# A change to a kernel

A Trainium2 kernel in raw Bass. Each change is traced through the code before it is run; then its result is given, and at the end why.

## The inputs

From the reference program:

~~~python
D_MODEL = 1024
BATCH = 1
SEQ = 256
DEPTH = 2
CHUNK = 64
Q_BLOCK = 128
CONV_DIM = D_MODEL // 2
CONV_WIDTH = 3
HG_HEADS = 4
HG_DK = 128
HG_DV = (D_MODEL // 2) // HG_HEADS
HG_FDIM = HG_HEADS * HG_DK
HG_WIDTH = HG_HEADS * HG_DV
SB_HEADS = 16
SB_HEAD_DIM = D_MODEL // SB_HEADS
SB_WIDTH = SB_HEADS * SB_HEAD_DIM
D_FF = 4 * D_MODEL
N_EVEN = (DEPTH + 1) // 2
N_ODD = DEPTH // 2
AB_IN = 3 * CONV_DIM + 2 * HG_FDIM + 2 * HG_WIDTH
AB_MIX = CONV_DIM + HG_WIDTH
AB_SPLITS = [CONV_DIM, 2 * CONV_DIM, 3 * CONV_DIM,
             3 * CONV_DIM + HG_FDIM, 3 * CONV_DIM + 2 * HG_FDIM,
             3 * CONV_DIM + 2 * HG_FDIM + HG_WIDTH]
EPS = 1e-6
SSM_GROUP = 16
N_GROUPS = D_MODEL // SSM_GROUP
SSM_STATE = 64
N_HEADS = 16
HEAD_DIM = D_MODEL // N_HEADS
ATTN_DIM = N_HEADS * HEAD_DIM
D_FF_2 = 4 * D_MODEL
N_A_LAYERS = DEPTH // 2
N_B_LAYERS = DEPTH - N_A_LAYERS
RMS_EPS = 1e-6
DT_MIN = 1e-3
DT_MAX = 1e-1
_drawn_inputs = setup_inputs
def setup_inputs(seed=0):
    out = dict(first_inputs(seed))
    for name, value in second_inputs(seed + 1).items():
        if name != "x":
            out[name + "_2"] = value
    return out
def setup_inputs(seed=0):
    import zlib
    import numpy as np
    out = dict(_drawn_inputs(seed))
    spreads = {}
    factors = {'norm_mix': 4.422,
     'norm_mlp': 20.273,
     'hg_norm': 64.0,
     'lb_logits': 6.332,
     'q_norm': 200.0,
     'k_norm': 200.0,
     'mix_norm_2': 60.011,
     'ssm_log_dt_2': 27.096,
     'ssm_a_re_2': 64.0,
     'ssm_a_im_2': 24.896,
     'ssm_b_re_2': 36.504,
     'ssm_b_im_2': 34.632,
     'ssm_c_re_2': 35.336,
     'ssm_c_im_2': 35.848,
     'kv_norm_2': 57.532,
     'mlp_norm_2': 31.239,
     'w_qkv': 5.119,
     'w_out_c': 5.06,
     'b_f_2': 7.678}
    for name, (base, spread) in spreads.items():
        noise = np.random.default_rng([zlib.crc32(name.encode()), seed]).standard_normal(out[name].shape)
        drawn = base * np.exp(spread * noise) if base else spread * noise
        out[name] = __import__('jax').numpy.asarray(drawn.astype(out[name].dtype))
    for name, factor in factors.items():
        out[name] = (out[name] * factor).astype(out[name].dtype)
    return out
~~~

## The kernel

This version passes the check below. Parts that the changes do not touch are left out, as marked.

~~~python
from contextlib import ExitStack
import numpy as np
import concourse.bass as bass
from concourse import mybir
F32 = mybir.dt.float32
F32R = mybir.dt.float32r
I32 = mybir.dt.int32
ALU = mybir.AluOpType
ACT = mybir.ActivationFunctionType
AX = mybir.AxisListType
P = 128
D = 1024
S = 256
KT = D // P
FF = 4 * D
CW = 2 * P
NB = S // P
EPS = 1e-6
UNITS = 6 * D // P
START_GROUPS = 4
ADA_COLS = 7 * 512 + P
MLP_CHUNKS = FF // CW
HG_HEADS = 4
HEADS = 16
HD = D // HEADS
ARENA = 24576
GROUPS = 64
GC = 16
# ... lines 29 to 31 left out
W = P + S
# ... lines 33 to 40 left out
Q_IN, Q_V0, Q_OUT0, Q_MLP0 = 0, 12, 14, 18
Q_QK, Q_V1, Q_OUT1, Q_MLP1 = 50, 58, 62, 66
# ... lines 43 to 46 left out
MLP_AT = (Q_MLP0, Q_MLP1, Q_MLP2, Q_MLP3)
# ... lines 48 to 51 left out
    def mark(self, *key):
        self.n += 1
        self.table[(self.name,) + key] = self.n
        return self.sem, 1
    def at(self, *key):
        return self.sem, self.table.get((self.name,) + key, 1)
    def last(self):
        return self.sem, self.n
# ... lines 60 to 65 left out
def write(nc, p, out, table):
    ctx = ExitStack()
    with ctx:
        pe, vec, act, pool, sp = nc.tensor, nc.vector, nc.scalar, nc.gpsimd, nc.sync
# ... lines 70 to 87 left out
        ident = sb("ident", [P, P])
        ones = sb("ones", [P, P])
        ones_h = sb("ones_h", [P, P])
        blk = sb("ones_blk", [P, P])
        eps16 = sb("eps_16th", [P, 1])
        eps = sb("eps", [P, 1])
        one = sb("one", [P, 1])
        halfpi = sb("halfpi", [P, 1])
        jt = sb("rotate", [P, P])
        rstd = sb("rstd", [P, S])
        gain = sb("gain", [P, KT])
        small = sb("small", [P, 64])
        arena = sb("arena", [P, ARENA])
# ... lines 101 to 103 left out
        ah = sb("mlp_hi", [P, 2 * S], F32R)
        al = sb("mlp_lo", [P, 2 * S], F32R)
        ptile = sb("params", [P, sum(w for _, w in PARAM_COLS)])
        PS = ctx.enter_context(nc.psum_tensor("PS", [P, 4096], F32))
        act_y = act_a
        par = {}
# ... lines 110 to 113 left out
        def bank(b, n=512):
            return PS[:, b * 512:b * 512 + n]
# ... lines 116 to 128 left out
        pool_step = signal("gpsimd_step")
        w_lo = signal("w_lo_ready")
        vec_mod = signal("modulation_ready")
        vec_norm = signal("vector_norm_step")
        vec_out = signal("vector_evacuated")
        vec_mlp = signal("vector_mlp_step")
        vec_mix = signal("vector_mixer_step")
        w_hi = signal("w_hi_ready")
        act_norm = signal("scalar_norm_step")
        ada_row = signal("ada_rows_copied")
        act_out = signal("scalar_evacuated")
        act_mlp = signal("scalar_mlp_step")
        act_mix = signal("scalar_mixer_step")
        w_used = signal("w_used")
# ... lines 143 to 146 left out
        pe_mix = signal("tensor_mixer_step")
# ... lines 148 to 151 left out
        u1, vt1, work1 = carve(16 * S, NB * D, ARENA - 16 * S - NB * D)
        qk1 = u1.rearrange("p (m t) -> p m t", m=16)
        vt1 = vt1.rearrange("p (b n) -> p b n", b=NB)
# ... lines 155 to 159 left out
        masks = [arena[:, ARENA - 1024 + n * P:ARENA - 1024 + (n + 1) * P] for n in range(8)]
# ... lines 161 to 205 left out
            pool.tensor_copy(masks[7], ident[:]).then_inc(*pool_step.mark("masks"))
# ... lines 207 to 225 left out
        def pe_group(g, row_bank=7):
            if g >= START_GROUPS + 1:
                pe.wait_ge(*ada_row.at(g - 1))
            for kh in range(2):
                t, here, n = ada_slot(g, kh)
                t = t.rearrange("p (a k n) -> p a k n", a=4, k=4)
                pe.wait_ge(here, 16 * n)
                for k in range(4):
                    for a in range(4):
                        m = pe.matmul(PS[32 * a:32 * a + 32, row_bank * 512:row_bank * 512 + P],
                                      cpad[:, 4 * kh + k, :], t[:, a, k, :], start=kh == 0 and k == 0,
                                      stop=kh == 1 and k == 3, skip_group_check=True, tile_position=(0, 32 * a))
                m.then_inc(*ada_read.mark(2 * (g - START_GROUPS) + kh))
        def act_rows(g, row_bank=7):
            act.wait_ge(*ada_read.at(2 * (g - START_GROUPS) + 1))
            if g >= 4:
                act.wait_ge(*ada_col.at(g - 4))
            act.activation(ada_rows[:, g % 4, :], bank(row_bank, P), ACT.Copy).then_inc(*ada_row.mark(g))
        def pe_columns(g, at=ADA_COLS):
            pe.wait_ge(*ada_row.at(g))
            pe.matmul(PS[:, at + 4 * g:at + 4 * g + 4], ada_rows[:, g % 4, :], ident[:, 0:97:32],
                      start=True, stop=True, skip_group_check=True).then_inc(*ada_col.mark(g))
        def vec_mod_add(a0, a1, at=ADA_COLS):
            vec.wait_ge(*ada_col.at(a1 // 4 - 1))
            vec.tensor_tensor(mod[:, a0:a1], PS[:, at + a0:at + a1], par["ada_b"][:, a0:a1],
                              ALU.add).then_inc(*vec_mod.mark(a1))
            vec.wait_ge(*vec_mod.last())
# ... lines 253 to 271 left out
        def pe_up(q, o_of, token_major=False, wide=False, first=None, apart=False, norm=None, free=False):
# ... lines 273 to 314 left out
        def half_bank(q, b=0):
            return lambda t: PS[:, (b + q % 2) * 512 + t * S:(b + q % 2) * 512 + (t + 1) * S]
        def pe_gemm(q0, n, evacuated, token_major=False, first=None, norm=None, after=None, free=False,
                    banks=None):
            for i in range(n):
# ... lines 320 to 322 left out
                pe_up(q, (banks or half_bank)(q), token_major, first=first if i == 0 else None,
                      norm=norm if i == 0 else None, free=free and i == n - 1)
                if after is not None and i in after:
                    after[i]()
        def act_copies(q0, n, dst, token_major=False, scale=None, before_last=None):
# ... lines 328 to 341 left out
        def vec_scaled(q0, n, dst, scale=None, before=None, after=None, b=0):
            for i in range(n):
# ... lines 344 to 347 left out
                vec.wait_ge(*w_used.at(q))
                o, z = dst[:, 2 * i:2 * i + 2, :], bank(b + q % 2).rearrange("p (a t) -> p a t", a=2)
                if scale is None:
                    m = vec.tensor_tensor(o, z, rstd2, ALU.mult)
                else:
                    m = vec.scalar_tensor_tensor(o, z, scale, rstd2, ALU.mult, ALU.mult)
# ... lines 354 to 363 stand in the diff
                for t in range(2):
                    tile = 2 * i + t
                    c = gate[:, tile:tile + 1] if gate is not None else one[:]
                    vec.scalar_tensor_tensor(x[:, tile, :], bank(q % 2)[:, t * S:(t + 1) * S], c,
                                             x[:, tile, :], ALU.mult, ALU.add).then_inc(
# ... lines 369 to 378 stand in the diff
            for k in range(KT):
                act_tile_hi(j, k, g, q0 + n - 1)
            for k in range(KT - per, KT):
                act_tile_square(j, k)
# ... lines 383 to 419 left out
        def split_of(j):
            return lambda k: act_norm.at(j, "hi", k), lambda k: vec_norm.at(j, "lo", k)
# ... lines 422 to 472 left out
        def pe_mlp(l, j, groups=None, between=None):
# ... lines 474 to 485 left out
            def down(q, c):
# ... lines 487 to 503 left out
                for i, (w, a) in enumerate(((wh, ah), (wh, al), (wl, ah))):
                    pe.wait_ge(*(act_mlp.at(l, c, "hi"), vec_mlp.at(l, c, "lo"), w_lo.at(q, 0))[i])
                    for kk in range(2):
# ... lines 507 to 510 left out
                        for n in range(KT):
                            m = pe.matmul(PS[:, n * S:(n + 1) * S], w[:, kk, n * P:(n + 1) * P],
                                          a[:, kk * S:(kk + 1) * S],
                                          start=c == 0 and kk == 0 and n % 2 == 0 and i == 0, stop=False,
                                          skip_group_check=True)
                m.then_inc(*w_used.mark(q))
            if l < 2:
                pe.wait_ge(*vec_norm.at(j, "shift lo"))
            up(q0, 0)
            for c in range(MLP_CHUNKS):
# ... lines 521 to 531 stand in the diff
            q0 = MLP_AT[l]
            def square(c):
                act.wait_ge(*vec_mlp.at(l, c, "evacuated"))
                if l < 2:
# ... lines 536 to 539 left out
                    act.wait_ge(*act_mlp.last())
# ... lines 541 to 549 left out
            for c in range(MLP_CHUNKS - 1):
# ... lines 551 to 553 left out
                if between is not None:
                    act_prep(q + 2)
                    square(c + 1)
# ... lines 557 to 564 stand in the diff
            split(MLP_CHUNKS - 1, q - 1)
            if q + 1 < TOTAL:
                act_prep(q + 1)
        def vec_mlp_program(l, j, between=None):
            q0 = MLP_AT[l]
            a2 = act_a[:].rearrange("p (a t) -> p a t", a=2)
            def evacuate(q, c):
                vec.wait_ge(*w_used.at(q))
# ... lines 573 to 602 left out
        def vec_mlp_end(l, j, gate, g=None):
# ... lines 604 to 737 left out
            def settle():
                vec.wait_ge(*vec_mix.last())
# ... lines 740 to 758 left out
        def vec_mixer0():
            lb, oml = small[:, 16:20], small[:, 20:24]
            def settle():
                vec.wait_ge(*vec_mix.last())
# ... lines 763 to 849 left out
            vec.wait_ge(*act_mix.at("hgrn root"))
            vec.reciprocal(kl[:, 0:S], kl[:, 0:S]).then_inc(*vec_mix.mark("hgrn rstd"))
            for h in range(HG_HEADS):
                vec.wait_ge(*pe_mix.at("hgrn spread", h))
                vec.tensor_tensor(heads(y_)[:, h, :], heads(y_)[:, h, :], hgrn_spread(h), ALU.mult).then_inc(
                    *vec_mix.mark("hgrn y", 4 + h))
            for m in range(4, 8):
# ... lines 857 to 877 stand in the diff
                act_prep(q + 1)
# ... lines 879 to 884 stand in the diff
                        act_wait_free(q, k)
                        act.activation(hh[:, k, :], xn[:, k, :], ACT.Identity, bias=shift[:, k:k + 1]).then_inc(
                            *act_norm.mark(2, "hi in full", k))
                if i < 8:
                    act.wait_ge(*vec_out.at(q))
# ... lines 890 to 905 stand in the diff
                        vec.scalar_tensor_tensor(hl[:, k, :], xn[:, k, :], shift[:, k:k + 1],
                                                 hh[:, k, :].bitcast(F32), ALU.add, ALU.subtract).then_inc(
                            *vec_norm.mark(2, "lo in full", k))
                if i < 8:
                    vec.wait_ge(*w_used.at(q))
                    b = qkv_bank(i, 0) + S
# ... lines 912 to 921 stand in the diff
            pe.matmul(o, vt[:, 0, h * HD:(h + 1) * HD], w_s0, start=True, stop=False, skip_group_check=True)
# ... lines 923 to 929 stand in the diff
            vec.wait_ge(*act_mix.at(name, "hi", pr))
# ... lines 931 to 1065 stand in the diff
            return t.rearrange("p (g c) -> p g c", g=GROUPS)
        def gic(t):
            return t.rearrange("p (g i c) -> p g i c", g=GROUPS, i=TAPS)
        to_out, toep, to_state = [arena[:, n * 8192:(n + 1) * 8192] for n in range(3)]
# ... lines 1070 to 1075 left out
        prod = adaf[:, 3072:4096]
        taps = prod
# ... lines 1078 to 1084 stand in the diff
        def act_ssm_steps():
            act.wait_ge(ssm_here, 48)
            act.activation(dt, ldt, ACT.Exp).then_inc(*act_mix.mark("ssm dt"))
        def act_ssm_rotations():
# ... lines 1089 to 1094 left out
        def vec_ssm_angles():
# ... lines 1096 to 1111 left out
            for part in (PI_A, PI_B, PI_C):
                vec.wait_ge(*vec_mix.last())
                vec.scalar_tensor_tensor(th, rn, -part, th, ALU.mult, ALU.add).then_inc(*vec_mix.mark())
            vec.wait_ge(*vec_mix.last())
# ... lines 1116 to 1118 left out
        def pool_settle():
            pool.wait_ge(*pool_step.last())
        def pool_inputs_to_states():
# ... lines 1122 to 1128 stand in the diff
            pool.memset(powr[0], 1.0)
            pool.memset(powi[0], 0.0).then_inc(*pool_step.mark())
# ... lines 1131 to 1156 left out
        TABLE_STEPS = 56
        def vec_table(n):
# ... lines 1159 to 1190 left out
            elif part == 0:
                vec.tensor_tensor(gic(to_out)[:, :, i, :], gc(cs), wide(powr[i + 1]), ALU.mult).then_inc(
                    *vec_mix.mark("table", n))
            elif part == 1:
                o = gic(to_out)[:, :, 7, :] if i < 7 else gc(csw)
                vec.tensor_tensor(o, gc(csw), wide(powi[i + 1]), ALU.mult).then_inc(*vec_mix.mark("table", n))
            else:
                o = gic(to_out)[:, :, 7, :] if i < 7 else gc(csw)
# ... lines 1199 to 1209 stand in the diff
                for n in range(8 * (c - 8), 8 * (c - 7)):
                    if n % 4 == 0 and c == 9:
                        pe.wait_ge(*act_mix.at("ssm taps", n // 4 - 2))
                    for a in range(4):
                        g = 4 * n + a
                        o = (6 + n // 4 % 2) * 512 + n % 4 * P
                        m = pe.matmul(PS[32 * a:32 * a + 32, o:o + P], xa_flat[:, g * GC:g * GC + 32],
                                      to_state[:, g * P:(g + 1) * P], start=True, stop=True, skip_group_check=True,
                                      tile_position=(0, 32 * a))
# ... lines 1219 to 1226 left out
            if 10 <= c <= 13:
                for n in range(4 * (c - 10), 4 * (c - 9)):
# ... lines 1229 to 1231 left out
                    else:
                        pe.wait_ge(*act_mix.at("ssm turned", n - 2))
                    for g in range(4):
                        m = pe.transpose(PS[:, b * 512 + g * P:b * 512 + (g + 1) * P],
# ... lines 1236 to 1241 stand in the diff
                    if c == 9:
                        act.wait_ge(*pe_mix.at("ssm taps", b - 2))
                    act.activation(tap_rows[:, b % 2 * 512:b % 2 * 512 + 512], bank(6 + b % 2), ACT.Copy).then_inc(
                        *act_mix.mark("ssm tap rows", b))
# ... lines 1246 to 1255 left out
        def pool_ssm_toeplitz():
# ... lines 1257 to 1261 left out
            for i in range(TAPS - 1):
                rows = (i + 1) * GC
# ... lines 1264 to 1406 left out
            def settle():
                vec.wait_ge(*vec_mix.last())
# ... lines 1409 to 1493 left out
        later, st = work2[:, 5 * W:5 * W + P], work2[:, 5 * W + P:5 * W + P + 32]
# ... lines 1495 to 1532 left out
            def settle():
                vec.wait_ge(*vec_mix.last())
# ... lines 1535 to 1562 left out
            def scores(h):
                po, pr = HD * (h % 2), h // 2
                if h >= 2:
                    pe.wait_ge(*act_mix.at("fox exp", h - 2))
                z = bank(h % 2)
                for c, w, b in ((0, P, 0), (P, S, 1)):
                    zb = z[:, c:c + w]
                    pe.matmul(zb, qk2[po:po + HD, pr, b * P:(b + 1) * P], qk2[po:po + HD, 8 + pr, 0:w],
                              start=True, stop=False, skip_group_check=True)
                    pe.matmul(zb, f_parts[po:po + 48, b * P:(b + 1) * P],
                              f_sel[po:po + 48, h:h + 1].to_broadcast([48, w]),
                              start=False, stop=False, skip_group_check=True)
                    pe.matmul(zb, f_sel[po:po + 48, 16 + h:17 + h].to_broadcast([48, P]), f_parts[po:po + 48, 0:w],
                              start=False, stop=False, skip_group_check=True)
                    m = pe.matmul(z[:, c + w - P:c + w], ident[:], later, start=False, stop=True,
                                  skip_group_check=True)
                m.then_inc(*pe_mix.mark("fox scores", h))
            def turned(h):
                wb = bank(2 + h % 2)
                pe.wait_ge(*vec_mix.at("fox scaled", h))
                if h >= 2:
                    pe.wait_ge(*act_mix.at("fox turned", h - 2))
                for c in (0, P, S):
                    m = pe.transpose(wb[:, c:c + P], we[h % 3][:, c:c + P], ident[:])
                m.then_inc(*pe_mix.mark("fox turned", h))
            def values(h):
                if h % 2 == 0 and h >= 4:
                    pe.wait_ge(*vec_mix.at("fox", "lo", h // 2 - 2))
                pe.wait_ge(*act_mix.at("fox turned", h))
                pe_attend_out("fox", h, fwt[h % 2][:, 0:S], fwt[h % 2][:, S:W], vt2)
# ... lines 1593 to 1685 left out
        gate1b, gate2b = mod[:, UNITS + 16:UNITS + 24], mod[:, UNITS + 40:UNITS + 48]
        SHIFTS = {1: mod[:, 24:32], 2: mod[:, UNITS:UNITS + 8], 3: mod[:, UNITS + 24:UNITS + 32]}
        NORMS = {1: gain, 2: gain, 3: gain,
# ... lines 1689 to 1696 left out
                w_here[q % 2], 16)
# ... lines 1698 to 1705 stand in the diff
                    sync_weights(g // 2)
# ... lines 1707 to 1719 left out
        def scalar_program():
# ... lines 1721 to 1735 left out
            act_mixer0()
# ... lines 1737 to 1752 stand in the diff
            act_ssm()
            act_glu()
            act_mlp_program(2, 5)
# ... lines 1756 to 1775 left out
        def vector_program():
# ... lines 1777 to 1792 left out
            vec_mod_add(16, 40)
            vec_gain(1, par["norm_mlp"][:, 0:KT], mod[:, 32:40])
# ... lines 1795 to 1809 stand in the diff
            vec_full(4, NORMS[4])
            vec_ssm()
            vec_glu(5, NORMS[5])
# ... lines 1813 to 1825 left out
        def tensor_program():
# ... lines 1827 to 1829 left out
            for g in range(START_GROUPS):
                pe_group(g, 2 + g)
                if g:
                    pe_columns(g - 1)
            pe_columns(START_GROUPS - 1)
# ... lines 1835 to 1844 stand in the diff
            pe_ssm()
            pe_gemm(Q_GLU, 8, vec_out.at, free=True, banks=lambda q: half_bank(q, 6),
                    first=(lambda k: act_mix.at("ssm hi", k), lambda k: vec_mix.at("ssm lo", k)))
# ... lines 1848 to 1892 left out
    both = lambda v: np.tile(v, 2)[:, None]
# ... lines 1894 to 1921 left out
~~~

## The check

Each version is built for the chip and then run in the instruction-level simulator with its race detector on. The run must end, and the outputs must be finite and agree with the reference within bounds. A version can fail by a data race, a semaphore race, a deadlock, NaN or inf, wrong values, a read of memory that it has not written, or a refusal by the build. The simulator fills memory that was never written with NaN and refuses most reads of bytes that still belong to an earlier tile. The race detector takes semaphore waits and drains, with what follows from them, as order. Queue order serves between TensorE's matmuls and transposes, except in the row-tile case below; on another engine it does not order a compute instruction's write after an earlier compute instruction's read, whatever the distance. It also counts as data races, when nothing orders them, two engines on one PSUM bank and 32-partition quadrant, reads included; two matmuls from different row tiles of one tiling mode into one bank and quadrant; and two Pool instructions in which different Q7 cores both read or both write the same 16 partitions, the cores being counted from each operand's start partition. A wait on an engine's compute instruction covers its earlier compute instructions. Most reads of SBUF or PSUM bytes last written under another tensor's name are refused, padding included.

## Change 1, to the kernel above

~~~diff
--- before.py
+++ after.py
@@ -354,10 +354,12 @@
                 m.then_inc(*vec_out.mark(q))
                 if after is not None and i in after:
                     after[i]()
-        def vec_residual(q0, j, gate, g):
+        def vec_residual(q0, j, gate, g, between=None):
             for i in range(4):
                 q = q0 + i
                 vec_prep(q + 1)
+                if between is not None and i in between:
+                    between[i]()
                 vec.wait_ge(*w_used.at(q))
                 if i == 3:
                     vec_tile_lo(j, 0, g)
@@ -369,10 +371,12 @@
                         *vec_norm.mark(j, "x", tile))
             for k in range(1, KT):
                 vec_tile_lo(j, k, g)
-        def act_residual(q0, j, g, n=4):
+        def act_residual(q0, j, g, n=4, between=None):
             per = KT // n
             for i in range(n):
                 act_prep(q0 + i + 1)
+                if between is not None and i in between:
+                    between[i]()
                 if i:
                     for k in range(per * (i - 1), per * i):
                         act_tile_square(j, k)
@@ -521,11 +525,10 @@
                 if c + 1 < MLP_CHUNKS:
                     up(q0 + 2 * c + 1, c + 1)
                 down(q0 + 2 * c + 2 if c + 1 < MLP_CHUNKS else q0 + 2 * c + 1, c)
-                if groups is not None and 1 <= c <= 14:
-                    if c % 2:
-                        pe_group(groups + c // 2)
-                    else:
-                        pe_columns(groups + c // 2 - 1)
+                if groups is not None and c - 1 in groups:
+                    pe_columns(groups[c - 1])
+                if groups is not None and c in groups:
+                    pe_group(groups[c])
                 if between is not None:
                     between(c)
         def act_mlp_program(l, j, groups=None, between=None):
@@ -557,8 +560,8 @@
                 else:
                     square(c + 1)
                     act_prep(q + 2)
-                if groups is not None and c % 2 and c <= 13:
-                    act_rows(groups + c // 2)
+                if groups is not None and c in groups:
+                    act_rows(groups[c])
                 if between is not None:
                     between(c)
             q = q0 + 2 * MLP_CHUNKS - 1
@@ -857,21 +860,63 @@
                 vec.wait_ge(*act_mix.at("hgrn hi", m))
                 vec.tensor_tensor(hl[:, m, :], heads(y_)[:, m - 4, :], hh[:, m, :].bitcast(F32),
                                   ALU.subtract).then_inc(*vec_mix.mark("hgrn lo", m))
+        MLP0_GROUPS = {1: 10, 3: 11, 5: 12, 7: 13, 9: 14, 11: 15, 12: 16, 13: 17}
+        QKV_GROUPS = {9: 18, 10: 19}
+        STICK_GROUPS = {0: 20, 2: 21, 4: 22, 6: 23}
         def qkv_bank(i, t):
             return (4 + 2 * (i % 2) + t) * 512
         def qkv_view(i):
+            if i >= 8:
+                return bank(4 + i % 2).rearrange("p (a n) -> p a n", a=2)
             return PS[:, 2048 + i % 2 * 1024:2048 + (i % 2 + 1) * 1024].rearrange("p (a n) -> p a n", a=2)[:, :, 0:S]
+        STRIPS_AT = {2: 0, 4: 1, 6: 2, 8: 3}
+        ROOT_AT = {3: 0, 5: 1, 7: 2, 9: 3}
+        RSTD_AT = {4: 0, 8: 1, 9: 2, 10: 3}
+        SPREAD_AT = {5: 0, 8: 1, 9: 2, 10: 3}
+        NORMED_AT = {6: 0, 9: 1, 10: 2, 11: 3}
+        def pair_of(n):
+            return qk1[:, 2 * n:2 * n + 2, :].rearrange("p m t -> p (m t)")
+        def head_sums(n):
+            return PS[:, 1024 + n * S:1024 + (n + 1) * S]
+        def pe_head_strips(n):
+            if n:
+                pe.wait_ge(*act_mix.at("stick root", n - 1))
+            for a in range(4):
+                pe.wait_ge(*act_mix.at("stick squares", 2 * n + a // 2))
+                m = pe.matmul(head_sums(n)[32 * a:32 * a + 32, :], blk[:, 0:P:4],
+                              head_sq[n % 2][:, a * S:(a + 1) * S], start=True, stop=True, skip_group_check=True,
+                              tile_position=(0, 32 * a))
+            m.then_inc(*pe_mix.mark("stick sums", n))
+        def pe_head_spread(n):
+            pe.wait_ge(*vec_mix.at("stick rstd", n))
+            if n:
+                pe.wait_ge(*vec_mix.at("stick qk normed", n - 1))
+            for a in (0, 2, 1, 3):
+                m = pe.matmul(PS[:, a * S:(a + 1) * S], half_heads[32 * a:32 * a + 32, :],
+                              head_rs[n][32 * a:32 * a + 32, :], start=True, stop=True, skip_group_check=True,
+                              tile_position=(32 * a, 0))
+            m.then_inc(*pe_mix.mark("stick spread", n))
         def pe_qkv():
             pe.wait_ge(*vec_norm.at(2, "shift lo"))
             for i in range(12):
                 q = Q_QK + i
                 if i >= 2:
                     pe.wait_ge(*act_out.at(q - 2))
-                width = S + 2 if i < 8 else S
-                pe_up(q, lambda t: PS[:, qkv_bank(i, t):qkv_bank(i, t) + width], i >= 8, i < 8,
-                      {0: split_of(2), 8: (lambda k: act_norm.at(2, "hi in full", k),
-                                           lambda k: vec_norm.at(2, "lo in full", k))}.get(i),
-                      True, 2 if i == 0 else None, i == 7)
+                if i < 8:
+                    pe_up(q, lambda t: PS[:, qkv_bank(i, t):qkv_bank(i, t) + S + 2], wide=True,
+                          first=None if i else split_of(2), apart=True, norm=None if i else 2, free=i == 7)
+                else:
+                    pe_up(q, half_bank(q, 4), True,
+                          first=(lambda k: act_norm.at(2, "hi in full", k),
+                                 lambda k: vec_norm.at(2, "lo in full", k)) if i == 8 else None)
+                if i in STRIPS_AT:
+                    pe_head_strips(STRIPS_AT[i])
+                if i in SPREAD_AT:
+                    pe_head_spread(SPREAD_AT[i])
+                if i - 1 in QKV_GROUPS:
+                    pe_columns(QKV_GROUPS[i - 1])
+                if i in QKV_GROUPS:
+                    pe_group(QKV_GROUPS[i])
         def act_qkv(shift):
             for i in range(12):
                 q = Q_QK + i
@@ -879,6 +924,16 @@
                 if i == 0:
                     act_part(2)
                     act_root(2)
+                if i == 1:
+                    act.wait_ge(*w_used.at(Q_QK - 1))
+                    act.wait_ge(*pool_step.at("stick mask"))
+                    act.activation(ah[:, 0:P], ident[:], ACT.Copy)
+                    act.activation(ah[:, P:S], mask_f, ACT.Copy).then_inc(*act_mix.mark("stick mask"))
+                if i in ROOT_AT:
+                    n = ROOT_AT[i]
+                    act.wait_ge(*pe_mix.at("stick sums", n))
+                    act.activation(head_rs[n], head_sums(n), ACT.Sqrt, bias=eps[:]).then_inc(
+                        *act_mix.mark("stick root", n))
                 if i == 7:
                     for k in range(KT):
                         act.wait_ge(*vec_norm.at(2, "normed", k))
@@ -890,16 +945,36 @@
                     for t in range(2):
                         o = qk1[:, 2 * i + t, :]
                         m = act.activation(o, o, ACT.Identity, bias=shift_out(i)[:, t:t + 1])
+                    m.then_inc(*act_out.mark(q))
+                    if i >= 4:
+                        act.wait_ge(*pe_mix.at("stick sums", i // 2 - 2))
+                    act.wait_ge(*act_out.at(q))
+                    act.activation(head_sq[i // 2 % 2][:, i % 2 * 512:i % 2 * 512 + 512], pair_of(i),
+                                   ACT.Square).then_inc(*act_mix.mark("stick squares", i))
                 else:
                     act.wait_ge(*w_used.at(q))
-                    m = act.activation(vt1[:, :, (i - 8) * CW:(i - 7) * CW], qkv_view(i), ACT.Copy)
-                m.then_inc(*act_out.mark(q))
+                    act.activation(vt1[:, :, (i - 8) * CW:(i - 7) * CW], qkv_view(i), ACT.Copy).then_inc(
+                        *act_out.mark(q))
+                if i in QKV_GROUPS:
+                    act_rows(QKV_GROUPS[i])
         def vec_qkv(g, shift):
+            def settle():
+                vec.wait_ge(*vec_mix.last())
             for i in range(12):
                 q = Q_QK + i
                 vec_prep(q + 1)
                 if i == 0:
                     vec_rstd(2)
+                if i == 2:
+                    front, back = small[:, 50:51], small[:, 51:52]
+                    vec.tensor_reduce(front, ident[:].rearrange("p (n a c) -> p n a c", n=4, a=2)[:, :, 0, :], AX.XY,
+                                      ALU.add).then_inc(*vec_mix.mark())
+                    settle()
+                    vec.tensor_scalar(back, front, -1.0, 1.0, ALU.mult, ALU.add).then_inc(*vec_mix.mark())
+                    settle()
+                    for c, ind in ((0, front), (64, back)):
+                        vec.tensor_scalar(half_heads[:, c:c + 64], ones[:, 0:64], ind, float(D // 16), ALU.mult,
+                                          ALU.mult).then_inc(*vec_mix.mark())
                 if i == 7:
                     for k in range(KT):
                         vec.wait_ge(*act_norm.at(2, "hi in full", k))
@@ -912,10 +987,41 @@
                     vec.tensor_copy(shift_out(i), PS[:, b:b + 513:512])
                     vec.tensor_tensor(qk1[:, 2 * i:2 * i + 2, :], qkv_view(i), rstd2, ALU.mult).then_inc(
                         *vec_out.mark(q))
+                if i in NORMED_AT:
+                    n = NORMED_AT[i]
+                    vec.wait_ge(*pe_mix.at("stick spread", n))
+                    for j in range(2):
+                        two = pair_of(2 * n + j)
+                        vec.scalar_tensor_tensor(two, two, par["q_norm"] if n < 2 else par["k_norm"], bank(j),
+                                                 ALU.mult, ALU.mult).then_inc(*vec_mix.mark("stick qk normed", n))
+                if i in RSTD_AT:
+                    n = RSTD_AT[i]
+                    vec.wait_ge(*act_mix.at("stick root", n))
+                    vec.reciprocal(head_rs[n], head_rs[n]).then_inc(*vec_mix.mark("stick rstd", n))
                 if i in (3, 4, 5, 6):
                     for k in (2 * i - 6, 2 * i - 5):
                         vec.scalar_tensor_tensor(xn[:, k, :], x[:, k, :], g[:, k:k + 1], rstd[:], ALU.mult,
                                                  ALU.mult).then_inc(*vec_norm.mark(2, "normed", k))
+        WA, WB = 6144, 16384
+        bt = [arena[:, WA + n * W:WA + (n + 1) * W] for n in range(4)]
+        om = [arena[:, WA + (4 + n) * W:WA + (5 + n) * W] for n in range(4)]
+        late = arena[:, WA + 8 * W:WA + 9 * W]
+        mask_f, half_heads = [arena[:, WA + 9 * W + n * P:WA + 9 * W + (n + 1) * P] for n in range(2)]
+        prs = [arena[:, WB + n * (W + 2):WB + (n + 1) * (W + 2)] for n in range(2)]
+        swt = [arena[:, WB + 800 + n * W:WB + 800 + (n + 1) * W] for n in range(4)]
+        head_rs = [arena[:, WB + 2400 + n * S:WB + 2400 + (n + 1) * S] for n in range(4)]
+        head_sq = [arena[:, 22528 + n * 1024:23552 + n * 1024] for n in range(2)]
+        def pe_pair_out(name, pr, wt, vt):
+            for b in range(NB):
+                for n in range(2):
+                    h = 2 * pr + n
+                    if b == 0:
+                        pe.wait_ge(*act_mix.at(name + " turned", h))
+                    o = PS[HD * n:HD * n + HD, (6 + pr % 2) * 512 + b * P:(6 + pr % 2) * 512 + S]
+                    w = wt[h % 4]
+                    m = pe.matmul(o, vt[:, b, h * HD:(h + 1) * HD], w[:, S:W] if b else w[:, 0:S], start=b == 0,
+                                  stop=b == 1, skip_group_check=True, tile_position=(0, HD * n))
+            m.then_inc(*pe_mix.mark(name, "out", pr))
         def pe_attend_out(name, h, w_s0, w_s1, vt):
             po, pr = HD * (h % 2), h // 2
             o = PS[po:po + HD, (6 + pr % 2) * 512:(6 + pr % 2) * 512 + S]
@@ -923,7 +1029,7 @@
             pe.matmul(o[:, P:S], vt[:, 1, h * HD:(h + 1) * HD], w_s1, start=False, stop=True,
                       skip_group_check=True).then_inc(*pe_mix.mark(name, "out", h))
         def act_pair_hi(name, pr):
-            act.wait_ge(*pe_mix.at(name, "out", 2 * pr + 1))
+            act.wait_ge(*pe_mix.at(name, "out", pr if name == "stick" else 2 * pr + 1))
             src = PS[:, (6 + pr % 2) * 512:(6 + pr % 2) * 512 + S]
             act.activation(hh[:, pr, :], src, ACT.Copy).then_inc(*act_mix.mark(name, "hi", pr))
         def vec_pair_lo(name, pr):
@@ -931,135 +1037,100 @@
             src = PS[:, (6 + pr % 2) * 512:(6 + pr % 2) * 512 + S]
             vec.tensor_tensor(hl[:, pr, :], src, hh[:, pr, :].bitcast(F32), ALU.subtract).then_inc(
                 *vec_mix.mark(name, "lo", pr))
-        bt = [work1[:, n * W:(n + 1) * W] for n in (0, 1, 2)]
-        om = [work1[:, n * W:(n + 1) * W] for n in (3, 4)]
-        ST0 = 5 * W
-        prs = [work1[:, ST0 + n * (W + 2):ST0 + (n + 1) * (W + 2)] for n in (0, 1)]
-        ST1 = ST0 + 2 * (W + 2)
-        swt = [work1[:, ST1 + n * W:ST1 + (n + 1) * W] for n in (0, 1)]
-        late, keep = rstd, work1[:, ST1 + 2 * W:ST1 + 3 * W]
-        sq2 = [work1[:, 0:512], work1[:, 512:1024]]
-        rs2 = [work1[:, 1024:1536], work1[:, 1536:2048]]
-        def pair_of(n):
-            return qk1[:, 2 * n:2 * n + 2, :].rearrange("p m t -> p (m t)")
         def pool_stick():
-            pool.wait_ge(*vec_mix.at("stick masks begun"))
-            pool.affine_select(out=late[:, P:S], in_=late[:, P:S], compare_op=ALU.is_ge, fill=0.0,
-                               base=0, pattern=[[1, P]], channel_multiplier=-1)
-            for c in (0, S):
-                m = pool.affine_select(out=keep[:, c:c + P], in_=keep[:, c:c + P], compare_op=ALU.is_ge,
-                                       fill=0.0, base=-1, pattern=[[1, P]], channel_multiplier=-1)
-            m.then_inc(*pool_step.mark("stick masks"))
+            pool.wait_ge(*vec_norm.at(2, "x", 0))
+            pool.memset(mask_f, -1e30).then_inc(*pool_step.mark())
+            pool.wait_ge(*pool_step.last())
+            pool.affine_select(out=mask_f, in_=mask_f, compare_op=ALU.is_ge, fill=0.0, base=0, pattern=[[1, P]],
+                               channel_multiplier=-1).then_inc(*pool_step.mark("stick mask"))
+        def diagonal(z):
+            return z.rearrange("p (a b) -> p a b", b=S)[:, :, 0:P]
         def pe_stick(side):
-            for n in range(8):
-                pe.wait_ge(*act_mix.at("stick squares", n))
-                if n >= 2:
-                    pe.wait_ge(*act_mix.at("stick root", n - 2))
-                pe.matmul(bank(2 + n % 2), blk[:], sq2[n % 2], start=True, stop=True).then_inc(
-                    *pe_mix.mark("stick sums", n))
-            pe.wait_ge(*vec_mix.at("stick qk normed", 7))
-            def scores(h):
-                n, po, pr = h % 2, HD * (h % 2), h // 2
-                if h >= 2:
-                    pe.wait_ge(*act_mix.at("stick om", h - 2))
-                else:
-                    pe.wait_ge(*act_mix.at("stick root", 7))
-                z = bank(n)
-                pe.matmul(z[:, 0:P], qk1[po:po + HD, pr, 0:P], qk1[po:po + HD, 8 + pr, 0:P], start=True,
-                          stop=True, skip_group_check=True)
-                pe.matmul(z[:, P:W], qk1[po:po + HD, pr, P:S], qk1[po:po + HD, 8 + pr, :], start=True,
-                          stop=True, skip_group_check=True).then_inc(*pe_mix.mark("stick scores", h))
-            def turned(h):
-                wb = bank(2 + h % 2)
-                pe.wait_ge(*vec_mix.at("stick weights", h))
-                if h >= 2:
-                    pe.wait_ge(*vec_mix.at("stick turned", h - 2))
-                for c in (0, P, S):
-                    m = pe.transpose(wb[:, c:c + P], bt[h % 3][:, c:c + P], ident[:])
-                m.then_inc(*pe_mix.mark("stick turned", h))
-            def values(h):
-                if h % 2 == 0 and h >= 4:
-                    pe.wait_ge(*vec_mix.at("stick", "lo", h // 2 - 2))
-                pe.wait_ge(*vec_mix.at("stick turned", h))
-                pe_attend_out("stick", h, swt[h % 2][:, 0:S], swt[h % 2][:, S:W], vt1)
-            for step in range(HEADS + 3):
-                if step < HEADS:
+            lower, later = ah[:, 0:P], ah[:, P:S].unsqueeze(1).to_broadcast([P, 2, P])
+            def scores(pr):
+                if pr == 0:
+                    pe.wait_ge(*vec_mix.at("stick qk normed", 3))
+                    pe.wait_ge(*act_mix.at("stick mask"))
+                for c, w, b in ((0, P, 0), (P, S, 1)):
+                    for n in range(2):
+                        if pr and c == 0:
+                            pe.wait_ge(*act_mix.at("stick om", 2 * pr - 2 + n))
+                        rows = slice(HD * n, HD * n + HD)
+                        pe.matmul(bank(n)[:, c:c + w], qk1[rows, pr, b * P:(b + 1) * P], qk1[rows, 8 + pr, 0:w],
+                                  start=c == 0, stop=False, skip_group_check=True)
+                for n in range(2):
+                    pe.matmul(diagonal(bank(n)), lower, later, start=False, stop=True,
+                              skip_group_check=True).then_inc(*pe_mix.mark("stick scores", 2 * pr + n))
+            def turned(pr):
+                for n in range(2):
+                    h = 2 * pr + n
+                    pe.wait_ge(*vec_mix.at("stick weights", h))
+                    if pr:
+                        pe.wait_ge(*act_mix.at("stick turned", h - 2))
+                    for c in (0, P, S):
+                        m = pe.transpose(bank(2 + n)[:, c:c + P], bt[h % 4][:, c:c + P], ident[:])
+                    m.then_inc(*pe_mix.mark("stick turned", h))
+            def values(pr):
+                if pr >= 2:
+                    pe.wait_ge(*vec_mix.at("stick", "lo", pr - 2))
+                pe_pair_out("stick", pr, swt, vt1)
+            for step in range(KT + 2):
+                if step < KT:
                     scores(step)
                 if step in side:
                     side[step]()
-                if 2 <= step <= HEADS + 1:
-                    turned(step - 2)
-                if step >= 3:
-                    values(step - 3)
+                if 1 <= step <= KT:
+                    turned(step - 1)
+                if step >= 2:
+                    values(step - 2)
         def act_stick(side):
-            act.wait_ge(*act_out.last())
-            for n in range(8):
-                if n >= 2:
-                    act.wait_ge(*pe_mix.at("stick sums", n - 2))
-                act.activation(sq2[n % 2], pair_of(n), ACT.Square).then_inc(*act_mix.mark("stick squares", n))
-                act.wait_ge(*pe_mix.at("stick sums", n))
-                if n >= 2:
-                    act.wait_ge(*vec_mix.at("stick qk normed", n - 2))
-                act.activation(rs2[n % 2], bank(2 + n % 2), ACT.Sqrt, bias=eps[:]).then_inc(
-                    *act_mix.mark("stick root", n))
-            act.wait_ge(*vec_mix.at("stick qk normed", 7))
-            for step in range(HEADS + 3):
-                if step < HEADS:
-                    h = step
-                    n = h % 2
-                    act.wait_ge(*pe_mix.at("stick scores", h))
-                    if h >= 3:
-                        act.wait_ge(*pe_mix.at("stick turned", h - 3))
-                    if h >= 2:
-                        act.wait_ge(*vec_mix.at("stick weights", h - 2))
-                    act.activation(bt[h % 3], bank(n)[:, 0:W], ACT.Sigmoid, scale=HD ** -0.5)
-                    act.activation(om[n], bank(n)[:, 0:W], ACT.Sigmoid, scale=-HD ** -0.5).then_inc(
-                        *act_mix.mark("stick om", h))
+            for step in range(KT + 2):
+                if step < KT:
+                    for h in (2 * step, 2 * step + 1):
+                        act.wait_ge(*pe_mix.at("stick scores", h))
+                        if h >= 4:
+                            act.wait_ge(*pe_mix.at("stick turned", h - 4))
+                            act.wait_ge(*vec_mix.at("stick weights", h - 4))
+                        z = bank(h % 2)[:, 0:W]
+                        act.activation(bt[h % 4], z, ACT.Sigmoid, scale=HD ** -0.5)
+                        act.activation(om[h % 4], z, ACT.Sigmoid, scale=-HD ** -0.5).then_inc(
+                            *act_mix.mark("stick om", h))
+                if 1 <= step <= KT:
+                    for h in (2 * step - 2, 2 * step - 1):
+                        act.wait_ge(*pe_mix.at("stick turned", h))
+                        if h >= 4:
+                            act.wait_ge(*pe_mix.at("stick", "out", h // 2 - 2))
+                        act.activation(swt[h % 4], bank(2 + h % 2)[:, 0:W], ACT.Copy).then_inc(
+                            *act_mix.mark("stick turned", h))
                 if step in side:
                     side[step]()
-                if step >= 3 and step % 2 == 0:
-                    act_pair_hi("stick", (step - 4) // 2)
+                if step >= 2:
+                    act_pair_hi("stick", step - 2)
         def vec_stick(side):
-            vec.wait_ge(*act_out.at(Q_OUT1 - 1))
-            vec.memset(late[:, 0:P], 0.0)
-            vec.memset(late[:, P:S], 1.0)
-            vec.memset(keep, 1.0).then_inc(*vec_mix.mark("stick masks begun"))
-            for n in range(8):
-                g = par["q_norm"] if n < 4 else par["k_norm"]
-                vec.wait_ge(*act_mix.at("stick root", n))
-                vec.reciprocal(rs2[n % 2], rs2[n % 2]).then_inc(*vec_mix.mark())
+            def settle():
                 vec.wait_ge(*vec_mix.last())
-                vec.scalar_tensor_tensor(pair_of(n), pair_of(n), g, rs2[n % 2], ALU.mult, ALU.mult).then_inc(
-                    *vec_mix.mark("stick qk normed", n))
-            vec.wait_ge(*vec_mix.last())
+            vec.memset(late, 0.0).then_inc(*vec_mix.mark())
+            settle()
+            vec.memset(late[:, P - 1:P], 1.0)
             for n in (0, 1):
-                vec.memset(prs[n][:, P:P + 1], 1.0)
-                vec.memset(prs[n][:, W + 1:W + 2], 1.0).then_inc(*vec_mix.mark())
-            vec.wait_ge(*pool_step.at("stick masks"))
-            for step in range(HEADS + 3):
-                if step < HEADS:
-                    h, q = step, prs[step % 2]
-                    o = om[step % 2]
-                    vec.wait_ge(*act_mix.at("stick om", h))
-                    vec.tensor_tensor_scan(q[:, 0:P][:, ::-1], o[:, 0:P][:, ::-1], late[:, P:S][:, ::-1], 1.0,
-                                           ALU.mult, ALU.max).then_inc(*vec_mix.mark())
-                    vec.tensor_tensor_scan(q[:, P + 1:W + 1][:, ::-1], o[:, P:W][:, ::-1], late[:, ::-1], 1.0,
-                                           ALU.mult, ALU.max).then_inc(*vec_mix.mark())
-                    vec.wait_ge(*vec_mix.last())
-                    vec.tensor_tensor(bt[h % 3][:, 0:P], bt[h % 3][:, 0:P], q[:, 1:P + 1], ALU.mult)
-                    vec.tensor_tensor(bt[h % 3][:, P:W], bt[h % 3][:, P:W], q[:, P + 2:W + 2],
-                                      ALU.mult).then_inc(*vec_mix.mark("stick weights", h))
+                vec.memset(prs[n][:, W:W + 1], 1.0).then_inc(*vec_mix.mark())
+            settle()
+            for step in range(KT + 2):
+                if step < KT:
+                    for h in (2 * step, 2 * step + 1):
+                        vec.wait_ge(*act_mix.at("stick om", h))
+                        if step:
+                            vec.wait_ge(*vec_mix.at("stick weights", h - 2))
+                        vec.tensor_tensor_scan(prs[h % 2][:, 0:W][:, ::-1], om[h % 4][:, ::-1], late[:, ::-1], 1.0,
+                                               ALU.mult, ALU.max).then_inc(*vec_mix.mark("stick later", h))
+                    for h in (2 * step, 2 * step + 1):
+                        vec.wait_ge(*vec_mix.at("stick later", h))
+                        vec.tensor_tensor(bt[h % 4], bt[h % 4], prs[h % 2][:, 1:W + 1], ALU.mult).then_inc(
+                            *vec_mix.mark("stick weights", h))
                 if step in side:
                     side[step]()
-                if 2 <= step <= HEADS + 1:
-                    h = step - 2
-                    vec.wait_ge(*pe_mix.at("stick turned", h))
-                    if h >= 2:
-                        vec.wait_ge(*pe_mix.at("stick", "out", h - 2))
-                    vec.tensor_tensor(swt[h % 2], bank(2 + h % 2)[:, 0:W], keep, ALU.mult).then_inc(
-                        *vec_mix.mark("stick turned", h))
-                if step >= 3 and step % 2 == 0:
-                    vec_pair_lo("stick", (step - 4) // 2)
+                if step >= 2:
+                    vec_pair_lo("stick", step - 2)
         def wide(t):
             return t.unsqueeze(2).to_broadcast([P, GROUPS, GC])
         def gc(t):
@@ -1078,7 +1149,6 @@
         def act_ssm_load():
             w0 = GROUPS * 3
             act.wait_ge(*vec_mod.at(96))
-            act.wait_ge(*vec_mix.at("stick qk normed", 7))
             act.dma_start(adaf[:, 26 * 64:29 * 64], p["ssm_in"][:, 0:w0]).then_inc(ssm_here, 16)
             act.dma_start(arena[:, 10240:12288], p["ssm_in"][:, w0:w0 + 2048]).then_inc(ssm_here, 16)
             act.dma_start(xa_flat, p["ssm_in"][:, w0 + 2048:w0 + 4096]).then_inc(ssm_here, 16)
@@ -1122,7 +1192,7 @@
             pool.wait_ge(*act_mix.at("ssm rotation"))
             pool.wait_ge(ssm_here, 48)
             pool.wait_ge(*vec_mix.at("stick", "lo", 7))
-            pool.wait_ge(*pe_mix.at("stick", "out", 15))
+            pool.wait_ge(*pe_mix.at("stick", "out", 7))
             lr, li = powr[1], powi[1]
             gtt(lr, er, co, ALU.mult)
             gtt(li, er, si, ALU.mult)
@@ -1199,11 +1269,13 @@
                 vec.tensor_tensor(gic(to_out)[:, :, i, :], gic(to_out)[:, :, i, :], o, ALU.subtract).then_inc(
                     *vec_mix.mark("table", n))
         def vec_ssm_tables(c, place):
-            for n in ((4 * c,) if place == 0 else (4 * c + 1, 4 * c + 2, 4 * c + 3)):
-                if n < TABLE_STEPS:
-                    vec_table(n)
+            if c == 0:
+                return
+            for n in ((4 * c - 4,) if place == 0 else (4 * c - 3, 4 * c - 2, 4 * c - 1)):
+                vec_table(n)
         tap_rows = adaf[:, 2048:3072]
         def pe_ssm_taps(c):
+            c -= 1
             if c == 8:
                 pe.wait_ge(*vec_mix.at("table", 31))
             if c in (8, 9):
@@ -1236,6 +1308,7 @@
                                          to_state[:, (4 * n + g) * P:(4 * n + g + 1) * P], ident[:])
                     m.then_inc(*pe_mix.mark("ssm turned", n))
         def act_ssm_taps(c):
+            c -= 1
             if c in (8, 9):
                 for b in (2 * (c - 8), 2 * (c - 8) + 1):
                     act.wait_ge(*pe_mix.at("ssm tap rows", b))
@@ -1698,8 +1771,8 @@
         def sync_program():
             sp.dma_start(par["c"], p["params"][:, 0:KT]).then_inc(par_here, 16)
             groups = {2: [4], 4: [5], 7: [6], 10: [7], 13: [8], 14: [9]}
-            groups |= {Q_MLP0 + 2 + 4 * n: [10 + n] for n in range(7)}
-            groups |= {Q_OUT1: [17], Q_OUT1 + 1: list(range(18, 24))}
+            groups |= {Q_MLP0 + 2 * c: [g] for c, g in MLP0_GROUPS.items()}
+            groups |= {Q_V1: [18], Q_V1 + 2: [19], Q_OUT1: [20], Q_OUT1 + 1: [21, 22, 23]}
             for g in range(START_GROUPS):
                 sync_group(g)
                 if g % 2:
@@ -1737,16 +1810,15 @@
             act.wait_ge(*vec_norm.at(1, "gain"))
             act_shift_hi(1, SHIFTS[1])
             act_residual(Q_OUT0, 1, NORMS[1])
-            act_mlp_program(0, 1, groups=10)
+            act_mlp_program(0, 1, groups=MLP0_GROUPS)
             act.wait_ge(*vec_norm.at(2, "gain"))
             act_shift_hi(2, SHIFTS[2])
             act_mlp_end(2, NORMS[2])
             act_qkv(SHIFTS[2])
-            side = {2 * n: (lambda n=n: act_rows(17 + n, 4)) for n in range(7)}
-            act_stick(side | {14: act_ssm_load, 16: act_ssm_steps, 18: act_ssm_rotations})
+            act_stick({c: (lambda g=g: act_rows(g, 4)) for c, g in STICK_GROUPS.items()} | {9: act_ssm_load})
             act.wait_ge(*vec_norm.at(3, "gain"))
             act_shift_hi(3, SHIFTS[3])
-            act_residual(Q_OUT1, 3, NORMS[3])
+            act_residual(Q_OUT1, 3, NORMS[3], between={1: act_ssm_steps, 2: act_ssm_rotations})
             act_mlp_program(1, 3, between=act_ssm_taps)
             act.wait_ge(*pool_step.at("toeplitz"))
             act_full(4)
@@ -1795,15 +1867,15 @@
             vec_shift_lo(1, SHIFTS[1])
             vec_residual(Q_OUT0, 1, gate1, NORMS[1])
             vec_mlp_program(0, 1)
-            vec_mod_add(40, 68)
+            vec_mod_add(40, 72)
             vec_gain(2, par["norm_mix"][:, KT:2 * KT], mod[:, UNITS + 8:UNITS + 16])
             vec_shift_lo(2, SHIFTS[2])
             vec_mlp_end(0, 2, gate2, NORMS[2])
             vec_qkv(NORMS[2], SHIFTS[2])
-            vec_stick({13: lambda: vec_mod_add(68, 96, 5 * 512), 17: vec_ssm_angles})
+            vec_stick({2: lambda: vec_mod_add(72, 80), 8: lambda: vec_mod_add(80, 96, 5 * 512)})
             vec_gain(3, par["norm_mlp"][:, KT:2 * KT], mod[:, UNITS + 32:UNITS + 40])
             vec_shift_lo(3, SHIFTS[3])
-            vec_residual(Q_OUT1, 3, gate1b, NORMS[3])
+            vec_residual(Q_OUT1, 3, gate1b, NORMS[3], between={2: vec_ssm_angles})
             vec_mlp_program(1, 3, between=vec_ssm_tables)
             vec.wait_ge(*pool_step.at("toeplitz"))
             vec_mlp_end(1, 4, gate2b)
@@ -1835,10 +1907,10 @@
             pe_mixer0()
             pe_gemm(Q_OUT0, 4, added(1, Q_OUT0),
                     first=(lambda k: act_mix.at("hgrn hi", k), lambda k: vec_mix.at("hgrn lo", k)), free=True)
-            pe_mlp(0, 1, groups=10)
+            pe_mlp(0, 1, groups=MLP0_GROUPS)
             pe_qkv()
-            pe_stick({2 * n + t: (lambda n=n, t=t: pe_columns(17 + n, 5 * 512) if t else pe_group(17 + n, 4))
-                      for n in range(7) for t in range(2)})
+            pe_stick({c: (lambda g=g: pe_group(g, 4)) for c, g in STICK_GROUPS.items()}
+                     | {c + 1: (lambda g=g: pe_columns(g, 5 * 512)) for c, g in STICK_GROUPS.items()})
             pe_gemm(Q_OUT1, 4, added(3, Q_OUT1), first=mixed_of("stick"), free=True)
             pe_mlp(1, 3, between=pe_ssm_taps)
             pe_full(4)
~~~

### Trace

1. Hunks, in order.
- `vec_residual`, `act_residual`: a `between` dict, called after the prep of trip i.
- `pe_mlp`, `act_mlp_program`: `groups` becomes a dict from chunk to ada group; columns come one chunk after the group.
- qkv: token-major trips i = 8..11 move to banks 4 and 5; per-head sums go to banks 2 and 3 (`head_sums`), spreads to banks 0 and 1, and the q/k norm runs inside the loop; ada groups 18 and 19 use bank 7.
- Arena: new places for bt, om, late, mask_f, half_heads, prs, swt, head_rs and head_sq.
- `pool_stick`: builds mask_f only. `pe_stick`, `act_stick`, `vec_stick`: two heads per step, swt copied by the scalar engine, `pe_pair_out` into banks 6 and 7.
- `act_ssm_load`: one wait removed. Pool: waits on out 7. Ssm tables and taps shift by one chunk. Sync: group places move. Programs: `vec_mod_add` is split at 72 and 80.

2. Arena spaces. WA = 6144: bt 6144..7680, om 7680..9216, late 9216..9600, mask_f 9600..9728, half_heads 9728..9856. WB = 16384: prs 16384..17156, swt 17184..18720, head_rs 18784..19808, head_sq 22528..24576. qk1 and vt1 take 0..6144. None of these overlap, and ARENA = 24576 holds them. The ssm load writes 10240:12288, clear of all of them. The place of xa_flat is left out.

3. Ada groups in MLP 0. Chunks 1,3,5,7,9,11,12,13 run groups 10..17. At c = 12 the tensor engine does columns(15), then group(16); at c = 13 columns(16), then group(17); at c = 14 columns(17). Columns(g) waits for `ada_row.at(g)`, so the next group cannot overwrite bank 7 rows before they are read. `vec_mod_add(40, 72)` waits for column 72//4-1 = 17. The counts agree.

4. qkv waits: does the order cycle? Strips(0) at PE i=2 need squares 0 and 1 (scalar i=0,1). Root 0 is at scalar i=3, rstd 0 at vector i=4, spread 0 at PE i=5, normed 0 at vector i=6. Middle: spread 1 at PE i=8 needs rstd 1 (vector i=8, which needs root 1 at scalar i=5) and normed 0. Last: spread 3 at PE i=10 needs rstd 3, vector i=10, preceded there by normed 2, which needs spread 2 from PE i=9. Every edge goes to an equal or earlier trip, and those between engines within one trip all go from the tensor engine to the vector engine, so these edges close no cycle.

5. `head_sums` banks: n = 0,1 lie in bank 2 and n = 2,3 in bank 3. Strips(n) wait for `"stick root", n - 1`, so the scalar read of the bank is over before the next write. The four column tiles write disjoint quadrants. This part is ordered.

6. `pe_head_spread`. `for a in (0, 2, 1, 3)` writes `PS[:, a*S:(a+1)*S]` with `tile_position=(32 * a, 0)`. Columns for a = 0 are 0..256 and for a = 1 are 256..512: both bank 0. Their row tiles are 0 and 32, the output spans all 128 partitions, and no wait stands between them. a = 2 and a = 3 do the same in bank 1 with row tiles 64 and 96. Could queue order serve? The check's rule excludes row tiles, and the Trainium skill's PSUM page says different row tiles may not access one bank at the same time and that software must order them. Putting a=2 between them separates them by one instruction, not by a completion wait. The suspicion stands: a PSUM bank conflict on the first spread, at i = 5.

7. Groups 18 and 19 in bank 7. Group 18 at PE i=9 follows `act_out.at(q - 2)`, trip 7, whose bank 7 evacuation is done. Columns(18) at i=10 write 3712+72 = 3784..3788, and columns(19) at i=11 write 3788..3792. These wait for `vec_mod_add(72, 80)`, placed in the vector's step 2 of stick, at default `ADA_COLS`.

8. Who overwrites 3784..3792 first? `pe_pair_out` for pr = 1 writes from (6+1)*512 = 3584 to 3840, covering them. It is values(1), at PE step 3. Its waits are act "stick turned" 2 and 3; `if pr >= 2` gives no wait on the vector. Earlier in PE step 3, scores(3) wait for om 4 and 5, whose vector waits reach only weights 0 and 1. Columns(21) wait for an ada row. turned(2) waits for `"stick weights"` 4 and 5. The vector issues weights 5 and only then runs `side[2]`, the read of PS 3784..3792. A wait on weights 5 covers earlier vector instructions, not this later one. `vec_mod` is not waited for by the tensor engine in the printed step. So the vector's read and the tensor write have no order: a race on bank 7 and on the bytes themselves.

9. Stick slots. om[h%4] is reused at h=4 after weights 0; bt[h%4] after turned 0 and weights 0; swt[h%4] after out 0; prs[h%2] after weights h-2. In scores, n=0 and n=1 use separate banks 0 and 1, so their row tiles do not meet; the full-row mask matmul follows in another tiling mode. Columns 0..384 of a bank: start only at c=0, then the later columns find clear bits and overwrite, and the mask adds on the diagonals at 0 and 256. Correct.

10. Scan: om reversed over 384 with late = 1 at columns 127 and, through `prs[...][W]`, a one at the end. The max with late restarts the product at the block-0 boundary. Weights read prs shifted by one: at column 127 they read prs[128], a block-1 value. Masked om values are sigmoid(+large) = 1. Column 383 reads the memset one. At column 127 of block 0 the strict mask `later >= row` also fills the diagonal and beyond, so bt there is zero for every row, and the product is harmless.

11. Later: group 23 columns are at PE step 7, in bank 5; `vec_mod_add(80, 96, 5*512)` at vector step 8 waits for column 23, and the load at scalar step 9 waits for `vec_mod.at(96)`. No cycle. Table steps: c = 1..15 with base 4c-4 gives 0..59, past `TABLE_STEPS` = 56 only if c reaches 15; whether `between` on the vector is called there is left out.

12. Weighing. Two unordered PSUM pairs are found: row tiles sharing banks 0 and 1 in the spread, met first, and the vector's read of mod columns 72..80 against values(1) in bank 7. The second holds even if the first is tolerated. Neither needs an unseen line. The forecast is a data race report.

Verdict before the run: it fails with a data race (chance of passing: 7 in 100).

### Result

The version failed with a data race.

~~~text
PsumBankConflict: PSUM bank conflict (core 0): PE WRITE(PS) and the earlier PE WRITE(PS) both use PSUM bank 0, partitions 0-31, and nothing orders them: the earlier instruction is PE instruction #3401 and engine PE is only synchronized with PE instructions through #3348. PSUM collision: two Tensor Engine matmuls from different row tiles (stationary operands at SBUF partitions 0 and 32, tiling mode 32x128) write the same PSUM bank quadrant (partitions 0-127 and 0-127) without ordering. The PE array runs different row tiles of one tiling mode concurrently; on trn2 this is NRT error 1004 (PSUM_COLLISION) at 4 or more fp32 columns per matmul and silently wrong sums at 1-2 columns.
Prior Instruction I-9002 :  PE Matmult wait:S[vector_mixer_step]>=92 out=[dt.float32@PS_set:[[4096, 128], [1, 256]]] in=[dt.float32@arena_set+18784:[[24576, 32], [1, 256]], dt.float32@arena_set+9728:[[24576, 32], [1, 128]]] start_tensor_calc=True stop_tensor_calc=True tile_size=(32, 128) tile_position=(0, 0) 
Current Instruction I-9004 :  PE Matmult out=[dt.float32@PS_set+256:[[4096, 128], [1, 256]]] in=[dt.float32@arena_set+805216:[[24576, 32], [1, 256]], dt.float32@arena_set+796160:[[24576, 32], [1, 128]]] start_tensor_calc=True stop_tensor_calc=True tile_size=(32, 128) tile_position=(32, 0) 
~~~

## Why change 1 failed

Another version passed the same check. Against the failing version:

~~~diff
--- before.py
+++ after.py
@@ -892,10 +892,13 @@
             if n:
                 pe.wait_ge(*vec_mix.at("stick qk normed", n - 1))
             for a in (0, 2, 1, 3):
+                if a == 1:
+                    pe.wait_ge(*pe_mix.at("stick spread", n, 0))
                 m = pe.matmul(PS[:, a * S:(a + 1) * S], half_heads[32 * a:32 * a + 32, :],
                               head_rs[n][32 * a:32 * a + 32, :], start=True, stop=True, skip_group_check=True,
                               tile_position=(32 * a, 0))
-            m.then_inc(*pe_mix.mark("stick spread", n))
+                if a >= 2:
+                    m.then_inc(*pe_mix.mark("stick spread", n, a - 2))
         def pe_qkv():
             pe.wait_ge(*vec_norm.at(2, "shift lo"))
             for i in range(12):
@@ -989,7 +992,7 @@
                         *vec_out.mark(q))
                 if i in NORMED_AT:
                     n = NORMED_AT[i]
-                    vec.wait_ge(*pe_mix.at("stick spread", n))
+                    vec.wait_ge(*pe_mix.at("stick spread", n, 1))
                     for j in range(2):
                         two = pair_of(2 * n + j)
                         vec.scalar_tensor_tensor(two, two, par["q_norm"] if n < 2 else par["k_norm"], bank(j),
@@ -1872,7 +1875,7 @@
             vec_shift_lo(2, SHIFTS[2])
             vec_mlp_end(0, 2, gate2, NORMS[2])
             vec_qkv(NORMS[2], SHIFTS[2])
-            vec_stick({2: lambda: vec_mod_add(72, 80), 8: lambda: vec_mod_add(80, 96, 5 * 512)})
+            vec_stick({0: lambda: vec_mod_add(72, 80), 8: lambda: vec_mod_add(80, 96, 5 * 512)})
             vec_gain(3, par["norm_mlp"][:, KT:2 * KT], mod[:, UNITS + 32:UNITS + 40])
             vec_shift_lo(3, SHIFTS[3])
             vec_residual(Q_OUT1, 3, gate1b, NORMS[3], between={2: vec_ssm_angles})
~~~

`pe_head_spread` issues `for a in (0, 2, 1, 3)`, writing `PS[:, a * S:(a + 1) * S]` with `tile_position=(32 * a, 0)`. With S = 256, a = 0 and a = 1 both fill bank 0 on all 128 partitions, from row tiles 0 and 32; a = 2 and a = 3 share bank 1. The message names the first pair: I-9002 at offset 0, and I-9004 at +256 whose operand is at 805216 = 32*24576 + 18784. No wait stands between them, and the matmul for a = 2 in between orders nothing.

The deciding rule is in the message and the PSUM skill page: two row tiles of one tiling mode may not write one bank and quadrant unordered; queue order does not serve.

The repair marks a = 2 as `"stick spread", n, 0` and waits for it before a = 1. That wait covers a = 0 as well, so both banks are free when a = 1 and a = 3 start. The mark on a = 3 becomes `"stick spread", n, 1`, and the vector engine waits for that one. This is a cure, since real completion now separates the tiles.

A chip would be harmed: each matmul has 256 fp32 columns, and the PSUM page measured error 1004 from 4 columns up.

The trace in hindsight. The forecast was right. Step 6 decided it, with the pair a = 0 and a = 1 in bank 0 that the message prints.



Step 8 named a second fault, the read of columns 3784..3792 at vector step 2 against `pe_pair_out` for pr = 1 at tensor step 3. The printed waits leave it unordered; the report stops at the first fault, so this race is not run. The passing version does not have it: `vec_mod_add(72, 80)` moves to side 0, ahead of `"stick weights"` 2 and 3, which turned(1) waits for before values(1) is issued.

The range of table steps in step 11 rested on left-out lines.

To carry over. When small-K matmuls are packed into row tiles, compute the bank of each output and require a completion wait or an explicit drain between different row tiles of one tiling mode that share a bank and quadrant; interleaving another bank's matmul is neither. When a PSUM read is moved into a later phase, look for the next writer of those columns and the wait that follows the read.
